# A change to a kernel

A Trainium2 kernel in raw Bass. Each change is traced through the code before it is run; then its result is given, and at the end why.

## The inputs

From the reference program:

~~~python
D_MODEL = 1024
BATCH = 1
SEQ = 512
DEPTH = 2
HEAD_DIM = 64
ROT_DIM = HEAD_DIM // 4
ROPE_THETA = 500000.0
NORM_EPS = 1e-6
Q_BLOCK = 128
D_FF = 2816
SB_HEADS = 4
NSA_HEADS = 8
NSA_GROUPS = 2
NSA_HPG = NSA_HEADS // NSA_GROUPS
NSA_CMP_LEN = 32
NSA_CMP_STRIDE = 16
NSA_CMP_HIDDEN = 2 * HEAD_DIM
NSA_SEL_LEN = 64
NSA_SEL_N = 16
NSA_WINDOW = 512
NSA_FORCED_SCORE = 1.0e4
DSA_HEADS = 4
DSA_IDX_HEADS = 8
DSA_IDX_DIM = 32
DSA_IDX_ROT = DSA_IDX_DIM // 4
DSA_TOPK = 256
SB_W = SB_HEADS * HEAD_DIM
NSA_QW = NSA_HEADS * HEAD_DIM
NSA_KVW = NSA_GROUPS * HEAD_DIM
DSA_QW = DSA_HEADS * HEAD_DIM
IN_WIDTHS = (SB_W, SB_W, SB_W,
             NSA_QW, NSA_KVW, NSA_KVW, NSA_KVW, NSA_KVW, NSA_KVW, NSA_KVW, 3 * NSA_HEADS,
             DSA_QW, HEAD_DIM, HEAD_DIM, DSA_IDX_HEADS * DSA_IDX_DIM, DSA_IDX_DIM, DSA_IDX_HEADS)
D_IN = sum(IN_WIDTHS)
DEPTH_2 = 1
HEADS_PER_GROUP = 8
DILATED_GROUPS = ((128, 1), (512, 4), (2048, 16))
N_GROUPS = len(DILATED_GROUPS)
def setup_inputs(seed=0):
    out = dict(first_inputs(seed))
    for name, value in second_inputs(seed + 1).items():
        if name != "x":
            out[name + "_2"] = value
    return out
def setup_inputs(seed=0):
    import zlib
    import numpy as np
    out = dict(_drawn_inputs(seed))
    spreads = {}
    factors = {'ffn1_norm': 2.922,
     'nsa_q_norm': 8.0,
     'nsa_k_norm': 8.0,
     'dsa_q_norm': 8.0,
     'dsa_k_norm': 8.0,
     'ffn2_norm': 4.012,
     'b_glu_2': 24.033,
     'b_conv_ln_2': 24.805,
     'rel_bias_table_2': 8.0,
     'g_pre_mix_2': 8.0,
     'b_dw_2': 31.689,
     'g_conv_ln_2': 8.0,
     'b_conv_out_2': 37.349,
     'g_post_mix_2': 8.0,
     'g_pre_ffn_2': 7.27,
     'g_post_ffn_2': 8.0}
    for name, (base, spread) in spreads.items():
        noise = np.random.default_rng([zlib.crc32(name.encode()), seed]).standard_normal(out[name].shape)
        drawn = base * np.exp(spread * noise) if base else spread * noise
        out[name] = jnp.asarray(drawn.astype(out[name].dtype))
    for name, factor in factors.items():
        out[name] = (out[name] * factor).astype(out[name].dtype)
    return out
~~~

## The kernel

This version passes the check below. Parts that the changes do not touch are left out, as marked.

~~~python
import math
import itertools
from contextlib import ExitStack
import numpy as np
import concourse.bass as bass
from concourse import mybir
P = 128
F32 = mybir.dt.float32
F32R = mybir.dt.float32r
ALU = mybir.AluOpType
ACT = mybir.ActivationFunctionType
AX = mybir.AxisListType
D, S, L = 1024, 512, 2
KD = D // P
TB = S // P
# ... lines 16 to 20 left out
UNIT = 8 * P
# ... lines 22 to 25 left out
HD, G, SB_H = 64, 2, 4
STRIDE, NC = 16, 32
# ... lines 28 to 32 left out
CU = S + CW - 1
BW = 640
B2_WIDTHS = dict(b_value=KD, b_gate=KD, b_dw=KD, w_dw=KD * CW, g_ln=KD, b_ln=KD, b_conv_out=KD, g_post_mix=KD, g_post_ffn=KD)
B2 = {n: (sum(list(B2_WIDTHS.values())[:i]), w) for i, (n, w) in enumerate(B2_WIDTHS.items())}
B2_COLS = sum(B2_WIDTHS.values())
SBUF_END = 229344
class Place:
    def __init__(self, nc, start):
        self.nc, self.at, self.most = nc, start, start
    def tensor(self, name, cols, dtype=F32):
        t = self.nc.alloc_sbuf_tensor_at(name, [P, cols], dtype, offset=self.at)
        self.at += -(-cols * 4 // 32) * 32
        assert self.at <= 229368, (name, self.at)
        return t
def program(nc, A, out, layers=L, dumps=()):
    n_units = A["units"].shape[0]
    fixed = Place(nc, 16512)
    x_at = fixed.at
    x = fixed.tensor("x", KD * S)
    h_hi_at = fixed.at
    h_hi = fixed.tensor("h_hi", KD * S, F32R)
    h_lo = fixed.tensor("h_lo", KD * S, F32R)
    raw = [fixed.tensor(f"unit_raw{s}", UNIT) for s in range(SLOTS)]
    w_hi, w_lo = [], []
    for i in range(SLOTS):
        if i == GATE_SLOTS:
# ... lines 59 to 68 stand in the diff
    ssq = fixed.tensor("ssq", S)
    diag = val[0]
    ident, ones = cst[:, 0:P], cst[:, P:2 * P]
    inv_d_sq = cst[:, 2 * P:3 * P]
    inv_d = inv_d_sq[:, 0:1]
    arena = fixed.at
# ... lines 75 to 83 left out
    part3 = Place(nc, mix.at)
    mix.at += 64
    o_hi = part3.tensor("o_hi", KD * S, F32R)
    o_lo = part3.tensor("o_lo", KD * S, F32R)
# ... lines 88 to 93 stand in the diff
    v_nat = mix.tensor("v_nat", TB * 512)
    small = mix.tensor("small", TB * SMALL)
    sb_t = mix.tensor("sb_t", 4 * S)
    kc_at = mix.at
# ... lines 98 to 102 left out
    before = Place(nc, o_t_at)
    xc = [(part1 if q % 2 else before).tensor(f"xc{q}", 4 * XW[q % 2], F32R) for q in range(4)]
    assert before.at <= o_t_at + KD * S * 4 + 64
    zn = [part1.tensor(f"zn{i}", 512) for i in range(TB)]
# ... lines 107 to 109 left out
    hid = [part1.tensor(f"hid{i}", NC if i < 2 else P) for i in range(4)]
# ... lines 111 to 115 left out
    def xc_moved(q, g, rows, first):
        return xc[q][rows, :].bitcast(F32).rearrange("p (n g w) -> p n g w", n=2, g=G)[:, :, g, first:first + S]
    def xc_blocks(q, part, i):
        at = STRIDE * (q % 2) + 2 * i + 1
# ... lines 120 to 127 stand in the diff
    qk_hi = nc.alloc_sbuf_tensor_at("qk_hi", [P, KD * S], F32R, offset=x_at)
    dk_hi = idle.tensor("dk_hi", S, F32R)
    qk_lo = nc.alloc_sbuf_tensor_at("qk_lo", [P, 9 * S], F32R, offset=heads_at)
    kc_lo = nc.alloc_sbuf_tensor_at("kc_lo", [P, NC], F32R, offset=kc_at)
    picked, mask_k = idle.tensor("picked", S), idle.tensor("mask_k", S)
    spread_c = [idle.tensor(f"spread_c{i}", S) for i in range(2)]
    part_o = idle.tensor("part_o", S)
    cmp_t, gate_z = idle.tensor("cmp_t", 256), idle.tensor("gate_z", S)
    tables = Place(nc, mc_at + 4 * (3 * P + S))
    neg_m, den, coef = tables.tensor("neg_m", 80), idle.tensor("den", 80), idle.tensor("coef", 80)
    kc_hi = tables.tensor("kc_hi", NC, F32R)
# ... lines 139 to 144 stand in the diff
    sig_c = [part3.tensor(f"sig_c{i}", S) for i in range(3)]
    part = [silu_tile for silu_tile in (part3.tensor(f"part{i}", S) for i in range(2))]
    norm_heads = (8, 8, 2)
    def w2(kv):
# ... lines 149 to 154 left out
    tri, mask_c, mask_strict, mask_cmp = const(P), const(S), const(P), const(TB * NC)
# ... lines 156 to 159 left out
    one_col = ones[:, 0:1]
    y = nc.alloc_sbuf_tensor_at("y", [P, KD * S], F32, offset=h_hi_at)
    b2 = nc.alloc_sbuf_tensor_at("block2_columns", [P, B2_COLS], F32, offset=SBUF_END - B2_COLS * 4)
# ... lines 163 to 170 left out
    ya = nc.alloc_sbuf_tensor_at("ya", [P, KD * S], F32, offset=merge.at)
# ... lines 172 to 175 left out
    o_lo2 = nc.alloc_sbuf_tensor_at("o_lo2", [P, 4 * S], F32R, offset=merge.at)
    sig2 = [merge.tensor(f"sig2_{i}", 2 * S) for i in range(3)]
    sig2.append(nc.alloc_sbuf_tensor_at("sig2_3", [P, 2 * S], F32, offset=sq_at))
# ... lines 179 to 187 left out
    neg_s2 = [neg_s2, nc.alloc_sbuf_tensor_at("neg_s2_1", [P, 1280], F32, offset=sq_at)] + [over_x.tensor(f"neg_s2_{i}", 1280) for i in (2, 3)]
# ... lines 189 to 194 left out
    y_mix = nc.alloc_sbuf_tensor_at("y_mix", [P, KD * S], F32, offset=c_hi_at)
# ... lines 196 to 203 left out
    bank = [nc.alloc_psum_tensor(f"bank{i}", [P, S], F32) for i in range(8)]
# ... lines 205 to 212 left out
    gate_sent = sem("gate_sent")
    stored, x_final, x_final_pool = sem("stored"), sem("x_final"), sem("x_final_pool")
    bias_made, bias_stored = sem("bias_made"), sem("bias_stored")
    bias_in = [sem(f"bias_in{i}") for i in range(2)]
# ... lines 217 to 223 stand in the diff
        s[n] = sem(n)
    nums = [v.num for v in s.values()]
    assert nums == list(range(nums[0], nums[0] + len(nums)))
    phase_sems = range(nums[0], nums[-1] + 1)
# ... lines 228 to 239 left out
    def split_hi(act, r, u):
# ... lines 241 to 243 left out
        nc.scalar.activation(w_hi[u % SLOTS][:], raw[u % SLOTS][:], ACT.Copy).then_inc(unit_hi, 1)
    def split_lo(dve, r, u):
        dve.wait_ge(unit_hi, SLOTS * r + u + 1)
        nc.vector.tensor_tensor(w_lo[u % SLOTS][:], raw[u % SLOTS][:], w_hi[u % SLOTS][:].bitcast(F32),
                                ALU.subtract).then_inc(unit_lo, 1)
    MIX1_UNITS, MIX1_EMPTY = 28, (26, 27)
    def first_gate_hi(act, r):
# ... lines 251 to 255 left out
        nc.scalar.activation(w_hi[u % SLOTS][:], raw[u % SLOTS][:], ACT.Copy).then_inc(unit_hi, 1 + len(MIX1_EMPTY))
    def first_gate_lo(dve, r):
        u = MIX1_UNITS
        dve.wait_ge(unit_hi, SLOTS * r + u + 1)
        nc.vector.tensor_tensor(w_lo[u % SLOTS][:], raw[u % SLOTS][:], w_hi[u % SLOTS][:].bitcast(F32),
                                ALU.subtract).then_inc(unit_lo, 1 + len(MIX1_EMPTY))
    def three(out_ap, w_h, w_l, r_h, r_l, first, last):
        nc.tensor.matmul(out_ap, w_h, r_h, start=first, stop=False)
        nc.tensor.matmul(out_ap, w_h, r_l, start=False, stop=False)
        return nc.tensor.matmul(out_ap, w_l, r_h, start=False, stop=last)
    def unit_product(pe, r, u, dst, hi, lo, k0=0, n=8, first=True, last=True, late=None, each=None):
# ... lines 267 to 277 left out
    def unit_part(pe, r, u, dst, first, end, arrive=False):
# ... lines 279 to 299 left out
    def tile_sum_pe(pe, k, no, dst, done, squares=None):
# ... lines 301 to 306 left out
    def spread_pe(pe, use):
        pe.wait_ge(s["stat_diag"], TB * (use + 1))
        nc.tensor.matmul(bank[6][:], ones, diag[:], start=True, stop=True).then_inc(s["rstd"], 1)
# ... lines 310 to 323 left out
    def scaled_hi(act, xk, hk, gain):
        nc.scalar.activation(hk, xk, ACT.Copy, scale=gain).then_inc(s["h_hi"], 1)
    def scaled_lo(dve, xk, hk, lk, gain, no):
        dve.wait_ge(s["h_hi"], no)
        nc.vector.scalar_tensor_tensor(out=lk, in0=xk, scalar=gain, in1=hk.bitcast(F32), op0=ALU.mult,
                                       op1=ALU.subtract).then_inc(s["h_lo"], 1)
# ... lines 330 to 379 left out
    def ffn_act(act, f, r, g=None, last=False):
        fence(act, f)
        stats_act(act, 0, eps_col[:, 0:1])
        with act.Fori(0, FT // 2) as i:
            for t in range(2):
# ... lines 385 to 389 left out
                nc.scalar.activation(act_hi[:, bass.ds(2 * i * S + t * S, S)], val[t][:], ACT.Copy).then_inc(s["act_hi"], 1)
# ... lines 391 to 406 left out
    def ffn_dve(dve, f, r, g=None, last=False):
# ... lines 408 to 414 left out
        with dve.Fori(0, FT // 2) as i:
            for t in range(2):
# ... lines 417 to 430 left out
                nc.vector.tensor_tensor(act_lo[:, a], val[t][:], act_hi[:, a].bitcast(F32),
                                        ALU.subtract).then_inc(s["act_lo"], 1)
        rd = r + FT // 2
        def down(i, final=False):
            for t in range(4):
# ... lines 436 to 440 left out
                if last:
                    ins = nc.vector.tensor_copy(y[:, a], bank[4 + t % 2][:])
                else:
                    ins = nc.vector.scalar_tensor_tensor(out=x[:, a], in0=bank[4 + t % 2][:], scalar=0.5, in1=x[:, a],
# ... lines 445 to 465 left out
    VALUE_BANKS, KV_BANKS, TURN_BANKS = [3, 4, 5, 6], (2, 1), (7, 0, 7, 0)
    def chunk_banks(c):
        return NAT_BANKS[c % 2] if c < 3 else VALUE_BANKS
    def natural_unit(pe, r, u, banks, k0, nk, cols, first, last, read=None, made=None, arrive=False, used=1, between=None):
# ... lines 470 to 512 left out
        unit_part(pe, r, 1, bank[1], 0, SPREAD_AT, arrive=True)
# ... lines 514 to 547 left out
        nc.tensor.transpose(bank[KV_BANKS[0]][:, 0:NC], kcn[0:NC, 0:P], ident[0:NC, 0:NC]).then_inc(s["cmp_turned"], 1)
        pe.wait_ge(s["t_out"], 3 * TB)
        gate_products(pe, r + 7, 0, 0, 24)
    def compress(pe, r, u, i):
        q = (u - 17) // 2
        if q == 0 and i == 0:
            pe.wait_ge(s["xc_in"], 16 * 8)
            pe.wait_ge(s["t_out"], TB + 1)
        if i == 0:
            pe.wait_ge(unit_lo, SLOTS * r + u + 1)
        dst = bank[KV_BANKS[q // 2]][:, 0:G * NC].rearrange("p (g c) -> p g c", g=G)
# ... lines 559 to 561 left out
    def mix1_act(act, f, r, l):
        fence(act, f)
        act.dma_start(mc[:], A["mixer_constants"]).then_inc(s["mixer_in"], 16)
        act.dma_start(gn[:], A["mixer_gains"][l]).then_inc(s["mixer_in"], 16)
        act.dma_start(x_kept, x[:]).then_inc(s["x_sent"], 16)
# ... lines 567 to 573 left out
        act.wait_ge(s["mixer_in"], 32)
        for u in range(MIX1_UNITS):
            def out_t(c, b):
                act.wait_ge(s["turned"], 4 * c + b + 1)
                src = bank[turn_bank(c, b)][:, 0:512].rearrange("p (j t) -> p j t", j=4)
                dst = heads_t[:, 4 * c * S:4 * (c + 1) * S].rearrange("p (j t) -> p j t", j=4)[:, :, b * P:(b + 1) * P]
                for lo, hi, scale in {0: ((0, 4, QS),), 1: ((0, 2, 1.0), (2, 4, QS)), 2: ((0, 4, 1.0),)}[c]:
                    a = nc.scalar.activation(dst[:, lo:hi, :], src[:, lo:hi, :], ACT.Copy, scale=scale)
                a.then_inc(s["t_out"], 1)
# ... lines 583 to 593 left out
            if u in (1, 2, 3, 4):
                q = u - 1
                act.wait_ge(s["x_val"], q + 1)
                act.wait_ge(s["pad"], 1)
                for g in range(G):
                    a = nc.scalar.activation(xc_made(q, 0, g), val[q % 2][64 * g:64 * g + 64, :], ACT.Copy)
                a.then_inc(s["x_hi"], 1)
            if u in (3, 4, 5, 6):
                q = u - 3
                act.wait_ge(s["x_hi"], q + 1)
                act.wait_ge(s["x_lo"], q + 1)
                act.dma_start(xc_moved(q, 0, slice(64, 128), 0), xc_moved(q, 0, slice(0, 64), 1)).then_inc(s["xc_in"], 16)
                act.dma_start(xc_moved(q, 1, slice(0, 64), 1), xc_moved(q, 1, slice(64, 128), 0)).then_inc(s["xc_in"], 16)
            if u in ends:
                if u == 9:
                    act.wait_ge(s["stat_rs"], 1)
                for b in range(TB):
# ... lines 611 to 613 left out
                    if c == 1 or c == 2:
                        act.wait_ge(s["turned"], 4 * (c - 1) + b + 1)
                    if c < 2:
                        nc.scalar.activation(zn[b][:], z[:], ACT.Copy, scale=rstd).then_inc(s["zn"], 1)
                    elif c == 2:
                        nc.scalar.activation(zn[b][:, 0:384], z[:, 0:384], ACT.Copy, scale=rstd)
                        nc.scalar.activation(small[:, b * SMALL:(b + 1) * SMALL], z[:, 416:512], ACT.Copy, scale=rstd)
                        nc.scalar.activation(zn[b][:, 384:512].rearrange("p (n d) -> p n d", n=4),
                                             z[:, 384:416].unsqueeze(1).to_broadcast([P, 4, IDX_D]), ACT.Copy, scale=rstd).then_inc(s["zn"], 1)
                    else:
                        nc.scalar.activation(v_nat[:, b * 512:(b + 1) * 512], z[:], ACT.Copy, scale=rstd)
            for c in range(3):
                for b, at in enumerate((10, 10, 11, 11) if c < 2 else (10, 10, 10, 10)):
                    if u == at + 4 * c:
                        n = norm_heads[c]
                        act.wait_ge(s["head_sum"], 4 * c + b + 1)
                        nc.scalar.activation(hstd[:, b * 8:b * 8 + n], hss[:, b * 8:b * 8 + n], ACT.Sqrt,
                                             bias=eps_col[:, 0:1], scale=1.0 / HD).then_inc(s["head_std"], 1)
            if u in (20, 23):
                kv = 0 if u == 20 else 1
                act.wait_ge(unit_used, SLOTS * r + (19 if kv == 0 else 23) + 1 + 1)
                for g in range(G):
                    n = 1 if kv == 0 else 4
                    nc.scalar.activation(hid[2 * kv + g][:, 0:n * NC].rearrange("p (n c) -> p n c", n=n),
                                         bank[KV_BANKS[kv]][:, g * NC:(g + 1) * NC].unsqueeze(1).to_broadcast([P, n, NC]), ACT.Silu).then_inc(s["hid"], 1)
            if u == 20:
                act.wait_ge(s["zn"], 12)
                sm = small[:].rearrange("p (b c) -> p b c", b=TB)
                nc.scalar.activation(sm[:, :, GATE:GATE + 24], sm[:, :, GATE:GATE + 24], ACT.Sigmoid).then_inc(s["gates"], 1)
            if u == 21:
                act.wait_ge(s["cmp_keys"], 1)
                nc.scalar.activation(kcn[0:NC, 0:P], bank[KV_BANKS[0]][0:NC, 128:256], ACT.Copy).then_inc(s["zn"], 1)
            if u == 24:
                act.wait_ge(s["head_sum"], 13)
                nc.scalar.activation(hstd[0:NC, 0:2], hss[0:NC, 0:2], ACT.Sqrt, bias=eps_col[0:NC, 0:1],
                                     scale=1.0 / HD).then_inc(s["head_std"], 1)
        act.wait_ge(s["vcb_zero"], 1)
        act.wait_ge(s["cmp_mm"], 1)
# ... lines 652 to 654 left out
        act.wait_ge(s["cmp_turned"], 1)
# ... lines 656 to 658 left out
        act.wait_ge(s["x_sent"], 16)
    def mix1_dve(dve, f, r):
        fence(dve, f)
        steps = [0]
        def link(ins):
            steps[0] += 1
            ins.then_inc(s["dve_step"], 1)
            dve.wait_ge(s["dve_step"], steps[0])
# ... lines 667 to 669 left out
        def squares(q, z, rows, n):
            dve.wait_ge(s["zn"], q + 1)
            if q > 0:
                dve.wait_ge(s["head_sum"], q)
                dve.wait_ge(s["roped"], q // 4 * 4)
            link(nc.vector.tensor_tensor(zsq[rows, 0:n * HD], z[rows, 0:n * HD], z[rows, 0:n * HD], ALU.mult))
            b = q % 4 if q < 12 else 0
            nc.vector.tensor_reduce(hss[rows, b * 8:b * 8 + n], zsq[rows, 0:n * HD].rearrange("p (h d) -> p h d", d=HD),
                                    AX.X, ALU.add).then_inc(s["head_sum"], 1)
# ... lines 679 to 689 left out
        def normalise(q, z, rows, n, gain, cos, sin):
            b = q % 4 if q < 12 else 0
            p = rows.stop
            dve.wait_ge(s["head_std"], q + 1)
# ... lines 694 to 699 left out
        for u in range(MIX1_UNITS):
# ... lines 701 to 704 left out
            if u in (1, 2, 3, 4):
                q = u - 1
                if q == 0:
                    dve.wait_ge(s["mixer_in"], 32)
                    for t in xc[1::2]:
                        z = nc.vector.memset(t[:].bitcast(F32).rearrange("p (n w) -> p n w", w=XW[1])[:, :, S:XW[1]], 0.0)
                    z.then_inc(s["pad"], 1)
                if q >= 2:
                    dve.wait_ge(s["x_lo"], q - 1)
                dve.wait_ge(unit_used, SLOTS * r + 2 + 1)
                link(nc.vector.tensor_tensor(val[q % 2][:], bank[q // 2][:], rs_full[:], ALU.mult))
                nc.vector.tensor_tensor(val[q % 2][:].rearrange("p (c l) -> p c l", l=STRIDE),
                                        val[q % 2][:].rearrange("p (c l) -> p c l", l=STRIDE),
                                        pe_t(q).unsqueeze(1).to_broadcast([P, S // STRIDE, STRIDE]), ALU.add).then_inc(s["x_val"], 1)
                dve.wait_ge(s["x_hi"], q + 1)
                for g in range(G):
                    z = nc.vector.tensor_tensor(xc_made(q, 1, g), val[q % 2][64 * g:64 * g + 64, :], xc_made(q, 0, g).bitcast(F32), ALU.subtract)
                z.then_inc(s["x_lo"], 1)
            if 2 <= u < 6:
                dve.wait_ge(unit_used, SLOTS * r + u + 1 + 1)
                nc.vector.scalar_tensor_tensor(out=sb_t[:, (u - 2) * S:(u - 1) * S], in0=bank[u][:], scalar=QS if u < 4 else 1.0,
                                               in1=rs_full[:], op0=ALU.mult, op1=ALU.mult).then_inc(s["sb_out"], 1)
            if u == 18:
                for b in range(TB):
                    squares(8 + b, zn[b], every, norm_heads[2])
            for c in range(3):
                for pair, at in enumerate((10, 11) if c < 2 else (12, 13)):
# ... lines 732 to 735 left out
                    if c < 2:
                        for b in blocks:
                            squares(4 * c + b, zn[b], every, n)
                    for b in blocks:
                        last = normalise(4 * c + b, zn[b], every, n, gn[:, c * 512:c * 512 + n * HD],
                                         cos16[:, b * 16:(b + 1) * 16], sin16[:, b * 16:(b + 1) * 16])
                        if c == 2:
                            link(last)
                            last = rope(zn[b][:, 128:512], every, 12, IDX_D, 4, cos8[:, b * 8:(b + 1) * 8], sin8[:, b * 8:(b + 1) * 8])
                        last.then_inc(s["roped"], 1)
            if u == 6:
                nc.vector.memset(vc_blk[:], 0.0).then_inc(s["vcb_zero"], 1)
            if u == 22:
                rows = slice(0, NC)
                squares(12, kcn, rows, 2)
                normalise(12, kcn, rows, 2, gn[0:NC, 1152:1280], cos_c[0:NC, :], sin_c[0:NC, :]).then_inc(s["roped"], 1)
        dve.wait_ge(s["gates"], 1)
# ... lines 753 to 755 left out
    SLOTS2 = JOBS * TB
    ORDER = (0, 2, 1, 3)
    QK_ORDER = (4, 0, 1, 2, 3, 5, 6, 7, 8)
# ... lines 759 to 765 stand in the diff
        if bt < 4:
            c = ORDER[j % 4]
            t, key = 2 * (bt % 2) + c % 2, 4 + bt // 2
# ... lines 769 to 796 left out
    def ring_uses(q):
        b, at = divmod(q, JOBS)
# ... lines 799 to 802 left out
        if b < TB and at == CMP_TURN:
            uses += [("turned", b, 0)]
# ... lines 805 to 809 left out
    ring_no = {use: k for k, use in enumerate(use for q in range(SLOT_END + 1) for use in ring_uses(q))}
    def ring_bank(use):
        return bank[2 + ring_no[use] % 3]
    def group_no(b, k):
# ... lines 814 to 824 stand in the diff
        if n:
            e, i = divmod(at, 24)
            assert i + n <= 24
            gate_pieces[q] = (e, i, i + n)
# ... lines 829 to 839 left out
    def gate_hi(act, r, e):
        act.wait_ge(raw_full[e % SLOTS], 16 * (r + e // SLOTS + 1))
        act.wait_ge(unit_used, SLOTS * r + e)
        nc.scalar.activation(w_hi[e % GATE_SLOTS][:], raw[e % SLOTS][:], ACT.Copy).then_inc(unit_hi, 1)
    def gate_lo(dve, r, e):
        dve.wait_ge(unit_hi, SLOTS * r + e + 1)
        nc.vector.tensor_tensor(w_lo[e % GATE_SLOTS][:], raw[e % SLOTS][:], w_hi[e % GATE_SLOTS][:].bitcast(F32),
                                ALU.subtract).then_inc(unit_lo, 1)
    def gate_copy(act, r, e, sent):
        act.wait_ge(unit_used, SLOTS * r + e + 2)
        act.wait_ge(gate_sent, sent + 16 * e)
        nc.scalar.activation(gate_z[:], bank[7][:], ACT.Copy).then_inc(s["gate_z"], 1)
# ... lines 852 to 855 left out
    def mix2_pe(pe, f, r):
# ... lines 857 to 875 left out
        def turn(n, kb):
            pe.wait_ge(s["job_exp"], 4 * n + 4)
            dst = ring(("turn", n, kb))
# ... lines 879 to 881 left out
        def values(n, kb):
# ... lines 883 to 888 left out
            dst = o_bank_of(b, bt // 2)
# ... lines 890 to 899 left out
        def spread_weights(b, k):
            pe.wait_ge(s["coef"], group_no(b, k) + 1)
            dst = ring(("spread", b, k))
            for i in range(4 if k < 2 else 2):
                for h in range(2):
                    m = place(b, 2 * k + i // 2, i % 2 + 2 * h) if k < 2 else place(b, 4, 2 * i + h)
                    mm = nc.tensor.matmul(dst[64 * h:64 * h + 64, i * P:(i + 1) * P], coef[:, m:m + 1].to_broadcast([P, HD]), ident,
# ... lines 907 to 912 left out
        def compressed(b):
            if b == 0:
                pe.wait_ge(s["split_lo"], 10)
            dst = [ring(("compressed", b, g)) for g in range(G)]
            for h in range(4):
                query = slice(h * S + b * P, h * S + (b + 1) * P)
                for p, (q, k) in enumerate(((qk_hi, kc_hi), (qk_hi, kc_lo), (qk_lo, kc_hi))):
                    for g in range(G):
                        half = slice(64 * g, 64 * g + 64)
                        mm = nc.tensor.matmul(dst[g][:, h * NC:(h + 1) * NC], q[half, query], k[half, :], start=(p == 0), stop=(p == 2))
            mm.then_inc(s["ring_in"], 2)
        def compressed_turn(b):
            pe.wait_ge(s["cmp_scaled"], b + 1)
            dst = ring(("turned", b, 0))
            for g in range(G):
                mm = nc.tensor.transpose(dst[:, g * P:(g + 1) * P], cmp_p[:, g * P:(g + 1) * P], ident)
            mm.then_inc(s["ring_in"], 1)
        def compressed_values(b):
            pe.wait_ge(s["ring_out"], ring_no["turned", b, 0] + 1)
            dst = ring(("compressed out", b, 0))
            for i in range(4):
                for g in range(G):
                    mm = nc.tensor.matmul(dst[64 * g:64 * g + 64, i * P:(i + 1) * P], vc_blk[:, i * P + 64 * g:i * P + 64 * g + 64],
                                          cmp_t[:, g * P:(g + 1) * P], start=True, stop=True, skip_group_check=True)
            mm.then_inc(s["ring_in"], 1)
        def stick(h, slot):
            half = slice(64 * (h % 2), 64 * (h % 2) + 64)
            if slot in Z_MADE:
                i = Z_MADE.index(slot)
                if i == 0 and h > 0:
                    pe.wait_ge(s["sb_out"], h)
                elif i > 0:
                    pe.wait_ge(s["sb_zm"], 3 * h + i)
                for j in STICK_BLOCKS[i]:
                    at = SB_OFF[j] - 512 * i
                    mm = nc.tensor.matmul(bank[6][:, at:at + S - j * P], sb_t[half, (2 + h // 2) * S + j * P:(2 + h // 2) * S + (j + 1) * P],
                                          sb_t[half, (h // 2) * S + j * P:(h // 2) * S + S], start=True, stop=True)
# ... lines 950 to 964 stand in the diff
                for j in range(TB):
                    n = S - j * P
                    mm = nc.tensor.matmul(bank[6][:, j * P:S], v_nat[:, j * 512 + (h // 2) * P:j * 512 + (h // 2 + 1) * P],
                                          sb_z[:, SB_OFF[j]:SB_OFF[j] + n], start=(j == 0), stop=(j == 3))
# ... lines 969 to 999 left out
    def mix2_act(act, f, r, l):
        fence(act, f)
        nc.scalar.preload_act_table_set("natural_log_exp_and_others")
        def stick(h, slot):
            if slot == EXP_SLOT:
                act.wait_ge(s["sb_zm"], 3 * (h + 1))
                nc.scalar.activation(sb_a[:], sb_z[:], ACT.Abs).then_inc(s["sb_abs"], 1)
            elif slot == EXP_SLOT + 1:
                act.wait_ge(s["sb_abs"], h + 1)
                nc.scalar.activation(sb_a[:], sb_a[:], ACT.Exp, scale=-1.0).then_inc(s["sb_e"], 1)
            elif slot == LN_SLOT:
                act.wait_ge(s["sb_e"], h + 1)
                nc.scalar.activation(sb_a[:], sb_a[:], ACT.Ln, bias=one_col).then_inc(s["sb_ln"], 1)
            elif slot == W_SLOT:
                act.wait_ge(s["sb_d"], 3 * (h + 1))
                nc.scalar.activation(sb_z[:], sb_z[:], ACT.Exp).then_inc(s["sb_w"], 1)
            elif slot == OUT_SLOT:
# ... lines 1017 to 1022 stand in the diff
        for i, t in enumerate(QK_ORDER):
            nc.scalar.activation(qk_hi_tile(t), tile(heads_t, t), ACT.Copy).then_inc(s["split_hi"], 1)
        nc.scalar.activation(kc_hi[:], kc_t[:], ACT.Copy).then_inc(s["split_hi"], 1)
        for q in range(SLOT_END + 1):
            b, at = divmod(q, JOBS)
            if 1 <= q <= SLOTS2:
# ... lines 1029 to 1033 left out
                nc.scalar.activation(prob[n % 2][:, c * S:c * S + w], neg_s[(q - 1) % 2][:, 0:w], ACT.Exp, scale=-1.0,
                                     bias=neg_m[:, m:m + 1], accum_out=den[:, m:m + 1]).then_inc(s["job_exp"], 1)
            if gate_ended(q):
                gate_copy(act, r, gate_ended(q), 16 * GATE_UNITS * l)
            if tile_of(q):
# ... lines 1039 to 1042 left out
                nc.scalar.activation(prob_t[t % 3][:], src[:], ACT.Copy).then_inc(s["ring_out"], 1)
            for ib, h in index_heads(q):
                m = 8 * (ib - 1) + h
                src = arrives(("index", ib, h))
                if m >= 2:
                    act.wait_ge(s["idx_acc"], m - 1)
                nc.scalar.activation(relu[m % 2][:, 0:(ib + 1) * P], src[:, 0:(ib + 1) * P], ACT.Relu).then_inc(s["ring_out"], 1)
            if b < TB and at == CMP_SCORES:
                for g in range(G):
                    src = arrives(("compressed", b, g))
                    if g == 0 and b > 0:
                        act.wait_ge(s["ring_in"], ring_no["turned", b - 1, 0] + 1)
                    nc.scalar.activation(cmp_s[:, g * P:(g + 1) * P], src[:, 0:P], ACT.Copy).then_inc(s["ring_out"], 1)
            if b < TB and at == CMP_TURN:
                src = arrives(("turned", b, 0))
# ... lines 1058 to 1063 stand in the diff
            if spread(q):
                g, w = group_no(*spread(q)), 512 if spread(q)[1] < 2 else 256
                src = arrives(("spread", *spread(q)))
                if g >= 2:
                    act.wait_ge(s["o_out"], g - 1)
                nc.scalar.activation(spread_c[g % 2][:, 0:w], src[:, 0:w], ACT.Copy).then_inc(s["ring_out"], 1)
# ... lines 1070 to 1076 left out
    def mix2_pool(pool, f, l):
        fence(pool, f)
        pool.dma_start(gates_kept[0], gate_z[:]).then_inc(gate_sent, 16)
        for q in range(SLOT_END + 1):
            if gate_ended(q):
                pool.wait_ge(s["gate_z"], gate_ended(q))
                pool.dma_start(gates_kept[gate_ended(q)], gate_z[:]).then_inc(gate_sent, 16)
# ... lines 1084 to 1092 left out
    def mix2_dve(dve, f, r):
        fence(dve, f)
        steps = [0]
        def link(ins):
# ... lines 1097 to 1102 stand in the diff
                i = Z_READ.index(slot)
                dve.wait_ge(s["sb_z"], 3 * h + i + 1)
                if i == 0 and h > 0:
                    dve.wait_ge(s["sb_o"], h)
                for j in STICK_BLOCKS[i]:
                    at, n, src = SB_OFF[j], S - j * P, SB_OFF[j] - 512 * i
                    if n > P:
                        nc.vector.tensor_copy(sb_z[:, at + P:at + n], bank[6][:, src + P:src + n])
                    ins = nc.vector.tensor_tensor(sb_z[:, at:at + P], bank[6][:, src:src + P], mask_strict, ALU.add)
                ins.then_inc(s["sb_zm"], 1)
            if slot == SP_SLOT:
# ... lines 1114 to 1119 stand in the diff
                at, n = 512 * i, 512 if i < 2 else 256
                nc.vector.tensor_tensor(sb_z[:, at:at + n], sb_z[:, at:at + n], bank[6][:, 0:n], ALU.subtract).then_inc(s["sb_d"], 1)
        def index_sum(b, h):
            m, n = 8 * (b - 1) + h, (b + 1) * P
            dve.wait_ge(s["ring_out"], ring_no["index", b, h] + 1)
            if h > 0:
                dve.wait_ge(s["idx_acc"], m)
            prev = index_s[:, 0:n] if h else mask_c[:, 512 - n:512]
            nc.vector.scalar_tensor_tensor(out=index_s[:, 0:n], in0=relu[m % 2][:, 0:n], scalar=sm[:, b, GATE + 24 + h:GATE + 25 + h],
                                           in1=prev, op0=ALU.mult, op1=ALU.add).then_inc(s["idx_acc"], 1)
        def compressed_shift(b):
# ... lines 1131 to 1135 left out
            nc.vector.tensor_tensor(cs, cs, cmp_m[:, 0:8].unsqueeze(2).to_broadcast([P, 8, NC]), ALU.subtract).then_inc(s["cmp_sub"], 1)
# ... lines 1137 to 1146 left out
        def weigh(b, k):
            m, n = place(b, 2 * k), 8 if k < 2 else 4
            dve.wait_ge(s["job_exp"], m + n)
            ins = nc.vector.reciprocal(coef[:, m:m + n], den[:, m:m + n])
            if k < 2:
                link(ins)
                for e in range(2):
                    c4 = coef[:, m + 4 * e:m + 4 * e + 4].rearrange("p (g h) -> p g h", g=G)
                    gates = gate_of(b)[:, 1 + k, :].rearrange("p (g h) -> p g h", g=G)[:, :, 2 * e:2 * e + 2]
                    ins = nc.vector.tensor_tensor(c4, c4, gates, ALU.mult)
            ins.then_inc(s["coef"], 1)
# ... lines 1158 to 1171 left out
        def reduce(a):
# ... lines 1173 to 1178 left out
            nc.vector.tensor_tensor_reduce(out=neg_s[a % 2][:, 0:n], in0=bank[a % 2][:, 0:n], in1=mask, scale=-1.0, scalar=3e38,
                                           op0=ALU.add, op1=ALU.min, accum_out=neg_m[:, m:m + 1]).then_inc(s["job_red"], 1)
            if b > 0 and j < 16:
                src = index_s if j == 0 else picked
                if j == 0:
                    dve.wait_ge(s["idx_acc"], 8 * b)
# ... lines 1185 to 1188 left out
        for i, t in enumerate(QK_ORDER):
            dve.wait_ge(s["split_hi"], i + 1)
            nc.vector.tensor_tensor(tile(qk_lo, t), tile(heads_t, t), qk_hi_tile(t).bitcast(F32), ALU.subtract).then_inc(s["split_lo"], 1)
        dve.wait_ge(s["split_hi"], 10)
        nc.vector.tensor_tensor(kc_lo[:], kc_t[:], kc_hi[:].bitcast(F32), ALU.subtract).then_inc(s["split_lo"], 1)
# ... lines 1194 to 1251 left out
    def mix3_act(act, f, r, gn_col, l):
# ... lines 1253 to 1258 left out
        for t in range(KD):
            nc.scalar.activation(tile(o_hi, t), tile(o_t, t), ACT.Copy).then_inc(s["o_hi"], 1)
# ... lines 1261 to 1266 left out
        for u in range(MERGE_UNITS):
# ... lines 1268 to 1273 left out
            act.wait_ge(s["ab_scaled"], m + 1)
            nc.scalar.activation(sig_ab[m % 2][:], sig_ab[m % 2][:], ACT.Sigmoid).then_inc(s["sig_ab"], 1)
            if m == 0:
                act.dma_start(x[:], x_kept).then_inc(s["x_back"], 16)
            act.wait_ge(s["m_val"], m + 1)
            nc.scalar.activation(tile(m_hi, m), val[0][:], ACT.Copy).then_inc(s["m_hi"], 1)
# ... lines 1280 to 1290 left out
    def mix3_dve(dve, f, r, gn_col):
        def scale_ab(m):
            dve.wait_ge(s[f"sig_in{m % 2}"], 16 * (m // 2 + 1))
            ab = sig_ab[m % 2][:].rearrange("p (e t) -> p e t", e=2)
            nc.vector.tensor_tensor(ab, ab, rs_full[:].unsqueeze(1).to_broadcast([P, 2, S]), ALU.mult).then_inc(s["ab_scaled"], 1)
# ... lines 1296 to 1301 left out
        for t in range(KD):
            dve.wait_ge(s["o_hi"], t + 1)
            nc.vector.tensor_tensor(tile(o_lo, t), tile(o_t, t), tile(o_hi, t).bitcast(F32), ALU.subtract).then_inc(s["o_lo"], 1)
            if t == 1:
                split_lo(dve, r, GATE_SLOTS)
        for u in range(MERGE_UNITS):
# ... lines 1308 to 1326 left out
            nc.vector.tensor_tensor(tile(m_lo, m), val[0][:], tile(m_hi, m).bitcast(F32), ALU.subtract).then_inc(s["m_lo"], 1)
# ... lines 1328 to 1383 left out
    def blk1_pe(pe, f, r):
# ... lines 1385 to 1446 left out
        def slot(p, t, lag):
# ... lines 1448 to 1484 left out
    def blk1_act(act, f, r):
# ... lines 1486 to 1512 left out
        def slot(p, t):
# ... lines 1514 to 1553 left out
            nc.scalar.activation(tile(qk[PAIRS % 2], e % 2), bank[e % 2][:], ACT.Copy).then_inc(s["gate_z"], 1)
    def blk1_dve(dve, f, r):
# ... lines 1556 to 1569 left out
        at = [0]
        def convolve(count, tiles):
            while count > 0 and at[0] < len(taps) and taps[at[0]][0] < tiles:
# ... lines 1573 to 1577 left out
                if k == 0:
                    dve.wait_ge(s["glu"], c + 1)
                    ins = nc.vector.tensor_scalar(val[0][:], u_conv[:, u0:u0 + S], w, bc("b_dw", c), ALU.mult, ALU.add)
                else:
                    dst = val[0][:] if k < CW - 1 else u_conv[:, u0 + CW - 1:u0 + CU]
                    ins = nc.vector.scalar_tensor_tensor(out=dst, in0=u_conv[:, u0 + k:u0 + k + S], scalar=w, in1=val[0][:],
# ... lines 1584 to 1615 left out
        def biased(n, burst):
            dve.wait_ge(s["job_sc"], n + burst + 1)
            for e in ((0, 2, 1), (4, 3, 5))[burst]:
                g, a, (_, h, b) = e // 2, n + e % 2, job2(n + e % 2)
                c0, w = spans(b)[0][g]
# ... lines 1621 to 1636 left out
        def slot(p, t):
# ... lines 1638 to 1687 left out
        unit_part(pe, r, 0, bank[2], 0, KD, arrive=True)
# ... lines 1689 to 1745 left out
    def blk2_act(act, f, r):
# ... lines 1747 to 1804 left out
        for u in range(8, MIX_FIRST):
# ... lines 1806 to 1820 left out
            if m is not None:
                act.wait_ge(s["m_val"], m + 1)
                nc.scalar.activation(tile(m_hi2, m), val[m % 2][:], ACT.Copy).then_inc(s["m_hi"], 1)
# ... lines 1824 to 1837 left out
    def blk2_dve(dve, f, r):
        fence(dve, f)
        dve.sem_inc(s["x_new"], 2)
        for t in range(4):
            dve.wait_ge(s["o_hi"], t + 1)
            nc.vector.tensor_tensor(tile(o_lo2, t), bank[t % 2][:], tile(o_hi2, t).bitcast(F32), ALU.subtract).then_inc(s["o_lo"], 1)
        dve.wait_ge(s["mean"], 1)
        for k in range(KD):
            uk = u_conv[:, k * CU + CW - 1:(k + 1) * CU]
            nc.vector.tensor_tensor(uk, uk, bank[5][:], ALU.subtract).then_inc(s["centred"], 1)
# ... lines 1848 to 1851 left out
        for k in range(KD + 1):
# ... lines 1853 to 1857 left out
            if k >= 1:
                dve.wait_ge(s["c_hi"], k)
                nc.vector.tensor_tensor(tile(c_lo, k - 1), val[(k - 1) % 2][:], tile(c_hi, k - 1).bitcast(F32),
                                        ALU.subtract).then_inc(s["c_lo"], 1)
# ... lines 1862 to 1865 left out
        for u in range(8, MIX_FIRST):
# ... lines 1867 to 1881 left out
            nc.vector.tensor_tensor(tile(m_lo2, m), val[m % 2][:], tile(m_hi2, m).bitcast(F32), ALU.subtract).then_inc(s["m_lo"], 1)
# ... lines 1883 to 1896 left out
    def blk2_pool(pool, f):
# ... lines 1898 to 1906 left out
        pool.wait_ge(s["x_back"], 16)
# ... lines 1908 to 1927 left out
    with nc.Block() as block:
# ... lines 1929 to 1990 left out
        def _(dve):
# ... lines 1992 to 2000 left out
                split_lo(dve, 0, u)
            for m in range(1, KD):
                dve.wait_ge(s["sq"], m + 1)
                if m >= 2:
# ... lines 2005 to 2010 stand in the diff
                mix1_dve(dve, f + 1, r + 17)
                mix2_dve(dve, f + 2, r + 24)
                mix3_dve(dve, f + 3, r + 28, 3 * KD * l + 2 * KD)
# ... lines 2014 to 2038 left out
def down_units(w):
    tiles = column_tiles(w)
    units = np.zeros((KD, 3, P, 8, P), np.float32)
    for j, n in enumerate((8, 8, 6)):
# ... lines 2043 to 2049 left out
def mixer_units(a, l):
    w, parts, at = a["w_in"][l], {}, 0
# ... lines 2052 to 2057 left out
    turned = np.concatenate([parts[n] for n in ("nkc", "nvc", "sb_q", "sb_k")], 1)
# ... lines 2059 to 2061 left out
    gates = whole_units(a["w_gate"][l]).reshape(3, KD, P, UNIT)
# ... lines 2063 to 2098 left out
def mixer_constants():
# ... lines 2100 to 2104 left out
    tables = [by_block(x) for x in (*rope_table(t, 16), *rope_table(t, 8))]
# ... lines 2106 to 2153 left out
~~~

## The check

Each version is built for the chip and then run in the instruction-level simulator with its race detector on. The run must end, and the outputs must be finite and agree with the reference within bounds. A version can fail by a data race, a semaphore race, a deadlock, NaN or inf, wrong values, a read of memory that it has not written, or a refusal by the build. The simulator fills memory that was never written with NaN and refuses most reads of bytes that still belong to an earlier tile. The race detector takes semaphore waits and drains, with what follows from them, as order. Queue order serves between TensorE's matmuls and transposes, except in the row-tile case below; on another engine it does not order a compute instruction's write after an earlier compute instruction's read, whatever the distance. It also counts as data races, when nothing orders them, two engines on one PSUM bank and 32-partition quadrant, reads included; two matmuls from different row tiles of one tiling mode into one bank and quadrant; and two Pool instructions in which different Q7 cores both read or both write the same 16 partitions, the cores being counted from each operand's start partition. A wait on an engine's compute instruction covers its earlier compute instructions. Most reads of SBUF or PSUM bytes last written under another tensor's name are refused, padding included.

## Change 1, to the kernel above

~~~diff
--- before.py
+++ after.py
@@ -59,10 +59,12 @@
             w_idle_at = fixed.at
         w_hi.append(fixed.tensor(f"unit_hi{i}", UNIT, F32R))
         w_lo.append(fixed.tensor(f"unit_lo{i}", UNIT, F32R))
+    ones_r = nc.alloc_sbuf_tensor_at("ones_r", [P, P], F32R, offset=fixed.at + P * 4)
     cst = fixed.tensor("constants", A["constants"].shape[1])
     gains = fixed.tensor("gains", A["gains"].shape[1])
     tiny = fixed.tensor("norm_small", 8)
     eps_col = fixed.tensor("eps_col", 2)
+    val_at = fixed.at
     val = [fixed.tensor(f"val{i}", S) for i in range(2)]
     sq_at = fixed.at
     sq = [fixed.tensor(f"sq{i}", S) for i in range(2)]
@@ -88,6 +90,7 @@
     m_hi = part3.tensor("m_hi", KD * S, F32R)
     m_lo = part3.tensor("m_lo", KD * S, F32R)
     mc_at = mix.at
+    tri_r = nc.alloc_sbuf_tensor_at("tri_r", [P, P], F32R, offset=mc_at)
     mc = mix.tensor("mixer_constants", A["mixer_constants"].shape[1])
     heads_at = mix.at
     heads_t = mix.tensor("heads_t", 12 * S)
@@ -120,8 +123,10 @@
         return xc_part(q, part)[:, :, at:at + STRIDE * (NC - 1) + 1:STRIDE]
     part2 = Place(nc, mix.at)
     sb_z = part2.tensor("sb_z", 1280)
+    sb_a_at = part2.at
     sb_a = part2.tensor("sb_a", 1280)
     relu, neg_s, index_s = val, sq, ssq
+    prob_at = part2.at
     prob = [part2.tensor(f"prob{i}", 4 * S) for i in range(2)]
     prob_t = [part2.tensor(f"prob_t{i}", S) for i in range(3)]
     idle = Place(nc, w_idle_at)
@@ -139,6 +144,10 @@
     assert tables.at <= heads_at
     cmp_m, top8 = idle.tensor("cmp_m", 16), idle.tensor("top8", 8)
     assert idle.at <= w_idle_at + 2 * (SLOTS - GATE_SLOTS) * UNIT * 4
+    sb_lo = nc.alloc_sbuf_tensor_at("sb_lo", [P, 1280], F32R, offset=sb_a_at)
+    prob_r = [nc.alloc_sbuf_tensor_at(f"prob_r{i}", [P, 4 * S], F32R, offset=prob_at + 4 * S * 4 * i) for i in range(2)]
+    val_r = [nc.alloc_sbuf_tensor_at(f"val_r{i}", [P, S], F32R, offset=val_at + S * 4 * i) for i in range(2)]
+    cmp_r = nc.alloc_sbuf_tensor_at("cmp_r", [P, 256], F32R, offset=part2.at)
     cmp_s = part2.tensor("cmp_s", 256)
     cmp_p = cmp_s
     sig_ab = [part3.tensor(f"sig_ab{i}", 2 * S) for i in range(2)]
@@ -217,7 +226,7 @@
     s = {}
     for n in ("gains_in bias_tab_in bias_mm bias_out_a bias_out_v glu qk_out o_out conv job_parts mean centred c_norm c_val c_hi c_lo ya_out x_post y_norm block_made sig_kept "
               "sq_summed stat_sum stat_std stat_rs stat_diag rstd h_f32 h_hi h_lo "
-              "dve_step x_val x_hi x_lo pad sb_out v_out t_out turned roped small_out hid cmp_mm cmp_keys cmp_turned mixer_in zn head_sum head_std gates vcb_zero x_sent x_back gate_z ab_scaled sig_in0 sig_in1 "
+              "dve_step x_val x_hi x_lo pad sb_hi sb_lo sb_out v_out t_out turned roped small_out hid cmp_mm cmp_keys cmp_turned mixer_in zn head_sum head_std gates vcb_zero x_sent x_back gate_z ab_scaled sig_in0 sig_in1 "
               "job_red job_sc job_exp job_tr job_pv pt_out ring_in ring_out o_part gate up sig_ab rs_out xc_in split_hi split_lo coef cmp_scaled sb_z sb_sp sb_c sb_w sb_o sb_d sb_zm sb_abs sb_e sb_ln idx_acc "
               "cmp_exp cmp_sub merged_o o_hi o_lo o_tr sig branches part_sum m_val m_hi m_lo "
               "silu prod act_hi act_lo x_new sq zeroed ssq_add").split():
@@ -759,7 +768,22 @@
     SB_OFF = {0: 0, 1: 512, 3: 896, 2: 1024}
     STICK_BLOCKS = ((0,), (1, 3), (2,))
     Z_MADE, Z_READ, SUM_MADE, SUM_READ = (0, 2, 4), (1, 3, 5), (11, 13, 15), (12, 14, 16)
-    EXP_SLOT, LN_SLOT, SP_SLOT, W_SLOT, PV_SLOT, OUT_SLOT = 6, 8, 10, 17, 19, 19
+    EXP_SLOT, LN_SLOT, SP_SLOT, LO_SLOT, W_SLOT, PV_SLOT, OUT_SLOT = 6, 8, 9, 10, 17, 19, 19
+    SB_CHUNKS = ((0, 512), (512, 512), (1024, 256))
+    def stick_hi(h, i):
+        if i == 2:
+            t = cmp_r
+        elif h < TB - 1:
+            return prob_r[i][:].rearrange("p (c t) -> p c t", t=S)[:, :, S - P:S]
+        else:
+            t = val_r[i]
+        return t[:].rearrange("p (c t) -> p c t", t=P)
+    def stick_lo(i):
+        at, n = SB_CHUNKS[i]
+        return sb_lo[:, at:at + n].rearrange("p (c t) -> p c t", t=P)
+    def stick_sum_of(h, j):
+        i, c0, n = {0: (0, 0, 4), 1: (1, 0, 3), 3: (1, 3, 1), 2: (2, 0, 2)}[j]
+        return stick_hi(h, i)[:, c0:c0 + n, :], stick_lo(i)[:, c0:c0 + n, :]
     def job(a):
         b, j = divmod(a, JOBS)
         bt = j // 4
@@ -814,11 +838,11 @@
         return 3 * b + k
     def o_bank_of(b, k):
         return bank[5]
-    GATE_FILL = ((7, 5, 7, 7, 9, 1, 11, 9, 4, 11, 6, 0, 7, 4, 8, 3, 8, 1, 7, 0),
-                 (7, 10, 3, 3, 9, 9, 9, 9, 6, 11, 4, 0, 3, 4, 2, 2, 3, 6, 5, 0),
-                 (3, 5, 1, 3, 5, 11, 4, 7, 6, 7, 4, 0, 3, 0, 3, 0, 1, 1, 4, 0),
-                 (2, 7, 0, 1, 2, 7, 8, 7, 2, 7, 0, 0, 0, 0, 4, 4, 4, 5, 0, 0),
-                 (1, 1, 1, 1, 1, 1, 1, 1))
+    GATE_FILL = ((7, 5, 7, 6, 9, 2, 10, 8, 6, 10, 6, 4, 4, 7, 8, 4, 5, 7, 7, 0),
+                 (7, 3, 3, 2, 8, 10, 1, 8, 7, 9, 4, 4, 3, 7, 4, 2, 2, 6, 5, 0),
+                 (2, 9, 0, 2, 4, 10, 8, 6, 6, 6, 3, 2, 1, 3, 2, 0, 0, 1, 4, 0),
+                 (1, 6, 0, 0, 3, 4, 7, 6, 3, 6, 0, 2, 0, 3, 3, 5, 3, 6, 0, 0),
+                 (2, 2, 1, 1, 1, 1, 2, 2))
     GATE_FIRST = 12
     gate_pieces, gate_end, at = {}, {0: -1}, 24 + GATE_FIRST
     for q, n in enumerate(itertools.chain(*GATE_FILL)):
@@ -950,15 +974,15 @@
                 mm.then_inc(s["sb_z"], 1)
             if slot in SUM_MADE:
                 i = SUM_MADE.index(slot)
-                pe.wait_ge(s["sb_sp"], h + 1)
+                pe.wait_ge(s["sb_lo"], h + 1)
                 if i > 0:
                     pe.wait_ge(s["sb_d"], 3 * h + i)
                 for j in STICK_BLOCKS[i]:
                     at, n = SB_OFF[j] - 512 * i, S - j * P
-                    mm = nc.tensor.matmul(bank[6][:, at:at + n], tri, sb_a[:, SB_OFF[j]:SB_OFF[j] + n], start=True, stop=(j == 3))
-                    for jj in range(j + 1, TB):
-                        mm = nc.tensor.matmul(bank[6][:, at + (jj - j) * P:at + n], ones, sb_a[:, SB_OFF[jj]:SB_OFF[jj] + S - jj * P],
-                                              start=False, stop=(jj == 3))
+                    for jj in range(j, TB):
+                        w, dst = tri_r[:] if jj == j else ones_r[:], bank[6][:, at + (jj - j) * P:at + n].rearrange("p (c t) -> p c t", t=P)
+                        for e, a in enumerate(stick_sum_of(h, jj)):
+                            mm = nc.tensor.matmul(dst, w, a, start=(jj == j and e == 0), stop=(jj == 3 and e == 1))
                 mm.then_inc(s["sb_c"], 1)
             if slot == PV_SLOT:
                 pe.wait_ge(s["sb_w"], h + 1)
@@ -1017,6 +1041,13 @@
                 act.wait_ge(s["sb_o"], h + 1)
                 rows = slice(64 * (h % 2), 64 * (h % 2) + 64)
                 nc.scalar.activation(o_t[rows, (h // 2) * S:(h // 2 + 1) * S], bank[6][rows, :], ACT.Copy).then_inc(s["sb_out"], 1)
+        def stick_high(h):
+            act.wait_ge(s["sb_sp"], h + 1)
+            if h == TB - 1:
+                act.wait_ge(s["idx_acc"], 8 * (TB - 1))
+            for i, (first, n) in enumerate(SB_CHUNKS):
+                a = nc.scalar.activation(stick_hi(h, i), sb_a[:, first:first + n].rearrange("p (c t) -> p c t", t=P), ACT.Copy)
+            a.then_inc(s["sb_hi"], 1)
         def arrives(use):
             act.wait_ge(s["ring_in"], ring_no[use] + 1)
             return ring_bank(use)
@@ -1058,6 +1089,7 @@
                 if b > 0:
                     act.wait_ge(s["ring_in"], ring_no["compressed out", b - 1, 0] + 1)
                 nc.scalar.activation(cmp_t[:], src[:, 0:256], ACT.Copy).then_inc(s["ring_out"], 1)
+                stick_high(b)
             if b < TB and at == CMP_OUT:
                 src = arrives(("compressed out", b, 0))
                 nc.scalar.activation(block_of(2, 4, b), src[:].rearrange("p (i t) -> p i t", i=4), ACT.Copy).then_inc(s["ring_out"], 1)
@@ -1097,6 +1129,7 @@
             steps[0] += 1
             ins.then_inc(s["dve_step"], 1)
             dve.wait_ge(s["dve_step"], steps[0])
+        nc.vector.tensor_copy(tri_r[:], tri)
         sm = small[:].rearrange("p (b c) -> p b c", b=TB)
         def stick(h, slot):
             if slot in Z_READ:
@@ -1114,6 +1147,12 @@
                 dve.wait_ge(s["sb_ln"], h + 1)
                 nc.vector.scalar_tensor_tensor(out=sb_a[:], in0=sb_z[:], scalar=0.0, in1=sb_a[:], op0=ALU.max,
                                                op1=ALU.add).then_inc(s["sb_sp"], 1)
+            if slot == LO_SLOT:
+                dve.wait_ge(s["sb_hi"], h + 1)
+                for i, (first, n) in enumerate(SB_CHUNKS):
+                    a = sb_a[:, first:first + n].rearrange("p (c t) -> p c t", t=P)
+                    ins = nc.vector.tensor_tensor(stick_lo(i), a, stick_hi(h, i).bitcast(F32), ALU.subtract)
+                ins.then_inc(s["sb_lo"], 1)
             if slot in SUM_READ:
                 i = SUM_READ.index(slot)
                 dve.wait_ge(s["sb_c"], 3 * h + i + 1)
@@ -2005,6 +2044,7 @@
                     dve.wait_ge(s["ssq_add"], m - 1)
                 nc.vector.tensor_tensor(ssq[:], ssq[:], sq[m % 2][:], ALU.add).then_inc(s["ssq_add"], 1)
             dve.wait_ge(consts_loaded, 16)
+            nc.vector.tensor_copy(ones_r[:], ones)
             with dve.Fori(0, L) as l:
                 r, f = l * PER_LAYER, l * PHASES
                 ffn_dve(dve, f, r, 3 * KD * l + KD)
~~~

### Trace

1. The hunks in order:
- `ones_r`, [P,P] F32R, at `fixed.at + P * 4`, just before `cst` is placed; `val_at` is saved.
- `tri_r`, [P,P] F32R, at `mc_at`.
- `sb_a_at` and `prob_at` are saved.
- `sb_lo` over `sb_a`, `prob_r[0..1]` over `prob`, `val_r` over `val`, `cmp_r` over `cmp_s`.
- Semaphores `sb_hi` and `sb_lo`.
- Slots: SP 10 to 9, new LO_SLOT 10; helpers `SB_CHUNKS`, `stick_hi`, `stick_lo`, `stick_sum_of`.
- `GATE_FILL` is redistributed.
- PE sum: waits `sb_lo`, uses F32R pairs into bank 6.
- ACT `stick_high(b)` at CMP_TURN.
- DVE: `tri_r` copy at the start of mix2, LO_SLOT subtraction, and `ones_r` copy before the layer loop.

2. Chunk geometry. `SB_OFF` gives j=0 at 0 (512 wide), j=1 at 512 (384), j=3 at 896 (128), j=2 at 1024 (256). `SB_CHUNKS` is (0,512), (512,512), (1024,256). `stick_sum_of` gives j=1 columns 0..2 of chunk 1, j=3 column 3, j=2 columns 0..1 of chunk 2. For j=0 the loop runs jj=0..3 with destinations at 0, 128, 256, 384 and widths 4, 3, 2, 1 blocks, equal to the operands. For j=3 there is one jj, with start at e=0 and stop at e=1. j=1 begins at bank column 0 and j=3 at 384, so their columns are disjoint; each group finishes before the next. The shapes agree.

3. Gate pieces, starting at i=12. Row 1: 7→19, 5→24; 7, 13, 22, 24; 10, 18, 24; 10, 16, 20, 24; 7, 15, 19, 24; 7, 14. Row 2 from 14: 21, 24; 3, 5, 13, 23, 24; 8, 15, 24; 4, 8, 11, 18, 22, 24; 2, 8, 13. Row 3: 15, 24; 2, 6, 16, 24; 6, 12, 18, 21, 23, 24; 3, 5, 6, 10. Row 4: 11, 17, 20, 24; 7, 13, 16, 22, 24; 3, 6, 11, 14, 20. Last: 22, 24; 1, 2, 3, 4, 6, 8. None crosses 24. The old table also completes 15 wraps and ends at 8. `assert i + n <= 24` holds and the total is unchanged.

4. Does the high part in `prob_r` overwrite live probabilities? For h<3, `[:, :, S - P:S]` is columns 384..511 of each 512 chunk. Blocks b=0..2 have causal widths of 128, 256 and 384, so those columns are free. At h=3 the width is 512 and `val_r` is used instead. `val` is also `relu`; ACT waits `idx_acc >= 24`, the last of the three index blocks, which covers every DVE read of `relu`. The job with j==0 of block 3 already waits `idx_acc` 24, so that count is reached without the stick. Closed, with the width expression itself among the omitted lines.

5. Does `cmp_r` destroy scores still being transposed? `src = arrives(("turned", b, 0))` stands before `stick_high(b)`; the transposes of `cmp_p` increment that `ring_in`, so PE has finished reading. The next `cmp_s` write is at CMP_SCORES of a later block. ACT has by then passed W_SLOT, with `sb_d >= 3 * (h + 1)`; DVE reached that after `sb_c`, which follows PE's last sum matmul. The exact interleaving is not printed, but the slot order supports it.

6. In-place low part: DVE reads `sb_a` and writes `sb_lo` on the same elements, after `sb_hi >= h+1`, which covers ACT's reads. PE waits `sb_lo >= h+1`, covering `sb_hi` transitively. The next Abs into `sb_a` waits the next head's `sb_zm`, behind the `sb_d` reads and hence behind PE. `sb_a` is then rewritten under its own name before the SP read. DVE reads the high part as `stick_hi(...).bitcast(F32)`, which keeps the writing tensor's name.

7. `tri_r`. The constants before `tables` add up to P + S + P + TB*NC = 3P + S, matching `mc_at + 4 * (3 * P + S)`, so `tri` is columns 0..127 at `mc_at`. DVE copies it onto itself under the new name. Its printed later reader is PE's sum, now through `tri_r[:]`; the DVE semaphore `sb_lo` covers the copy. Layer 2 reloads all of `mc` by DMA in mix1 before the copy reads `tri`. No stale name here.

8. `ones_r`. `cst` is allocated at the `fixed.at` that the previous line used, and `ones = cst[:, P:2 * P]` starts P*4 = 512 bytes in. `ones_r` therefore holds exactly the bytes of `ones`. DVE runs `nc.vector.tensor_copy(ones_r[:], ones)` once, after `consts_loaded`, and from there the last writer's name is `ones_r`. Does anything still read them as "constants"? Yes: `nc.tensor.matmul(bank[6][:], ones, diag[:], ...)` in `spread_pe`, unchanged, and `one_col = ones[:, 0:1]` as the Ln bias. No printed line reloads `cst` in the loop.

9. The order for `spread_pe`: it waits `stat_diag >= TB * (use + 1)`. The printed DVE stream puts the copy before `ffn_dve` of layer 0, and the DVE's statistics come in the phases, although the producer of `stat_diag` is not printed. The first spread thus reads after the copy. There is no race with that read, but it reads under the name `constants` bytes last written under `ones_r`, which the check refuses. Even if some earlier PE use ran first, the Ln with `one_col` in mix2 comes later and has the same mismatch. The values themselves would be right, 1.0 being exact in F32R.

10. Legality: the F32R stationary and moving operands are all written by DVE or ACT into F32R tensors, each moving operand has at most 512 columns, and outputs stay in one bank. No new space is taken, as every new tensor overlays old ones.

11. Weighing: the stick split, gate table and waits hold. What stands is the in-place `ones_r` copy, with `ones` and `one_col` still read under the old name. It is met on every schedule, in the first layer's statistics. The forecast is a refused read; the remaining doubt is whether the alias counts when the bytes are identical.

Verdict before the run: it reads memory that it has not written, or goes out of bounds (chance of passing: 27 in 100).

### Result

The version read memory that it had not written, or went out of bounds.

~~~text
RuntimeError: Attempt to read data for sbuf tensor constants_65 (id: 22) accessed memory that's potentially conflicting with
  - ones_r_64 (line 62, 
~~~

## Trying a fix

Steps 8 and 9 found it: the refused tensor `constants_65` is `cst`, and `ones_r_64` is the alias written by the DVE copy; the cut message does not name the reader. `ones` and `one_col` must read through `ones_r`; only the copy's source stays `cst`.

~~~diff
--- before.py
+++ after.py
@@ -71,5 +71,5 @@
     ssq = fixed.tensor("ssq", S)
     diag = val[0]
-    ident, ones = cst[:, 0:P], cst[:, P:2 * P]
+    ident, ones = cst[:, 0:P], ones_r[:].bitcast(F32)
     inv_d_sq = cst[:, 2 * P:3 * P]
     inv_d = inv_d_sq[:, 0:1]
@@ -2045,5 +2045,5 @@
                 nc.vector.tensor_tensor(ssq[:], ssq[:], sq[m % 2][:], ALU.add).then_inc(s["ssq_add"], 1)
             dve.wait_ge(consts_loaded, 16)
-            nc.vector.tensor_copy(ones_r[:], ones)
+            nc.vector.tensor_copy(ones_r[:], cst[:, P:2 * P])
             with dve.Fori(0, L) as l:
                 r, f = l * PER_LAYER, l * PHASES
~~~

Every user of `ones`, including `one_col`, now names the tensor that last wrote the bytes, with the same F32 values and no new space. `spread_pe` waits on DVE work after the copy. The risk is a left-out reader that runs before the copy, or a direct slice of `cst`, or a fault in the stick overlays that the first refusal hid. A pass is likelier than not. Chance of passing: 77 in 100.

The patched version passed the check.

The run confirms that reading through `ones_r` passes the check; it was not run on a chip. The copy stays, and so do the bytes and the order, so the patch only quiets the check and gives up nothing of the change. The cause's "must read through `ones_r`" is too strong: separate columns for `ones_r` would also end the overlap. `tri_r` over `mc` has the same pattern, but no printed reader uses `tri` after its copy.

## Why change 1 failed

The rule is the check's own: most reads of bytes last written under another tensor's name are refused, whatever their values. Before the change the ones had a single name, that of `cst`, and no printed line wrote them under another.

Only the checker objects. The copy puts ones back in place, and 1.0 should survive F32R unchanged. The table's contents are left out, and a chip was not run.

The trace in hindsight. The trace's forecast was right. Step 8 decided it, and step 9 holds with it, though the producer of `stat_diag` is left out. Recounting the gate table of step 3 gives 356 for the old and the new table, so 12 + 356 = 15 * 24 + 8 for both.

The result settles step 11's doubt: the alias counts even when the bytes are identical. The failing run stopped too soon to test step 7's "No stale name here". The patched version keeps `tri_r` over `mc` and passes, which supports it. Step 5's interleaving and step 4's job widths rest on left-out lines. The patched version keeps that code, which supports both.

To carry over. When a change lays a second tensor name over bytes of another tensor and writes through it, list every remaining reader of those bytes under the old name, slices such as `one_col` included. Under this check, most such reads after the write are refused even if the values are equal, unless the bytes were written again under the old name in between, as the reload of `mc` does for `tri`.
